# A change to a kernel

A Trainium2 kernel in raw Bass. Each change is traced through the code before it is run; then its result is given, and at the end why.

## The inputs

From the reference program:

~~~python
D_MODEL = 1024
BATCH = 1
SEQ = 256
DEPTH = 4
N_MIXERS = 3
BLOCK = 128
N_BUCKETS = 32
MAX_DISTANCE = 128
N_BIAS_CH = 16
DA_HEADS = 8
DA_QK_DIM = 64
DA_V_DIM = 2 * DA_QK_DIM
SB_HEADS = 16
SB_DIM = D_MODEL // SB_HEADS
SW_Q_HEADS = 16
SW_KV_HEADS = 4
SW_DIM = 64
SW_WINDOW = 128
D_FF = 2752
CONV_W = 3
EPS = 1e-6
NEG = -1e30
N_A = (DEPTH + 2) // 3
N_B = (DEPTH + 1) // 3
N_C = DEPTH // 3
DEPTH_2 = 1
PLE_DIM = 256
D_POOL = 512
POOL_WINDOWS = (2, 4, 8, 16)
N_POOL_GROUPS = len(POOL_WINDOWS)
POOL_GROUP = D_POOL // N_POOL_GROUPS
D_ATTN = D_MODEL - D_POOL
N_HEADS = 8
HEAD_DIM = D_ATTN // N_HEADS
MOBA_BLOCK = 256
MOBA_TOPK = 3
Q_CHUNK = 32
NUM_BUCKETS = 32
D_FF_2 = 2816
CONV_WIDTH = 3
D_IN = D_POOL + 3 * D_ATTN
_drawn_inputs = setup_inputs
def setup_inputs(seed=0):
    out = dict(first_inputs(seed))
    for name, value in second_inputs(seed + 1).items():
        if name != "x":
            out[name + "_2"] = value
    return out
def setup_inputs(seed=0):
    import zlib
    import numpy as np
    out = dict(_drawn_inputs(seed))
    spreads = {}
    factors = {'sw_sinks': 4.085, 'conv_b_2': 5.066}
    for name, (base, spread) in spreads.items():
        noise = np.random.default_rng([zlib.crc32(name.encode()), seed]).standard_normal(out[name].shape)
        drawn = base * np.exp(spread * noise) if base else spread * noise
        out[name] = __import__('jax').numpy.asarray(drawn.astype(out[name].dtype))
    for name, factor in factors.items():
        out[name] = (out[name] * factor).astype(out[name].dtype)
    return out
~~~

## The kernel

This version passes the check below. Parts that the changes do not touch are left out, as marked.

~~~python
from contextlib import ExitStack
import numpy as np
import concourse.bass as bass
import concourse.mybir as mybir
from concourse.alu_op_type import AluOpType as ALU
F32 = mybir.dt.float32
F32R = mybir.dt.float32r
ACT = mybir.ActivationFunctionType
P = 128
S = 256
QB = 128
D = 1024
DT = D // P
FT = 22
RING = 3
# ... lines 16 to 33 left out
        ("sb", 12), ("wo", 4), ("up", FT), ("down", DT),
        ("sw", 6), ("wo", 4), ("up", FT), ("down", DT),
        ("da", 12), ("wo", 4), ("up", FT), ("down", DT),
        ("mix", 9), ("wo", 4), ("up", FT), ("down", DT),
        ("gate", 4)):
    STAGES.append((_kind, _at, _count))
    _at += _count
SLOTS = 5
# ... lines 42 to 48 stand in the diff
FIRST_WEIGHTS = {}
for _kind, _first, _count in STAGES:
    FIRST_WEIGHTS[_first] = len(WEIGHTS)
    if _kind == "down":
        WEIGHTS += [_first + (UNITS * _j + UNITS - 1) // FT for _j in range(DOWN)]
    else:
        WEIGHTS += ([_first] if _kind == "gate" else []) + [_first + _j for _j in range(_count)]
CHUNKS = len(WEIGHTS)
EXP_AND_LN = 6
WINDOWS = (2, 4, 8, 16)
POOL_STEPS = sum(w.bit_length() - 1 + 4 for w in WINDOWS[:-1])
HALF = P // 2
def lambda_init(layer):
    return 0.8 - 0.6 * float(np.exp(-0.3 * layer))
def build(nc, xT, w_std, params, consts, lam, onehot, tables, pT, out):
    ctx = ExitStack()
    with ctx:
        def sb(name, shape, dt=F32):
            return ctx.enter_context(nc.sbuf_tensor(name, shape, dt))
        def sem(name):
            return ctx.enter_context(nc.semaphore(name))
# ... lines 70 to 76 left out
        act_hi, act_lo = act_both[:, :, 0, :], act_both[:, :, 1, :]
# ... lines 78 to 96 left out
        u_sb = sb("u_sb", [P, 4, S])
# ... lines 98 to 104 left out
        mixed_hi, mixed_lo = act_hi[:, FT - DT:FT, :], act_lo[:, FT - DT:FT, :]
        mix_rstd = acc[:, S:2 * S]
        cgate, cval = tmp[:, 0:3, :], tmp[:, 3:6, :]
        banks = [ctx.enter_context(nc.psum_tensor(f"bank{b}", [P, 2 * S], F32)) for b in range(8)]
        pj = banks[0:3]
        val_bank = banks[3:6]
# ... lines 111 to 118 left out
        bank_free = sem("bank_free")
# ... lines 120 to 148 left out
        xg_done = sem("xg_done")
        raw_used = sem("raw_used")
        first_scaled = sem("first_scaled")
        hf_done = sem("hf_done")
        h_hi_done = sem("h_hi_done")
        h_lo_even = sem("h_lo_even")
        h_lo_odd = sem("h_lo_odd")
# ... lines 156 to 162 stand in the diff
        act_hi_done = sem("act_hi_done")
        act_free = sem("act_free")
        stacked = sem("stacked")
        bias_in = [sem(f"bias_in{b}") for b in range(2)]
        scores_done = sem("scores_done")
        scores_taken = sem("scores_taken")
        dve_step = sem("dve_step")
        nmax_ready = sem("nmax_ready")
        sink_shift = sem("sink_shift")
        exp_done = sem("exp_done")
# ... lines 173 to 211 left out
        def param(name, k=0, width=1):
            at = PARAM[name] + k
            return par[:, bass.ds(at, width)] if not isinstance(at, int) else par[:, at:at + width]
        def gain_of(app, k):
            if app == 8:
                return both_gains[:, k:k + 1]
            if app > 8:
                return param("ffn_pre", k)
            return param(("attn_norm", "ffn_norm")[app % 2], app // 2 * DT + k)
        def is_wide(ffn, j):
# ... lines 222 to 227 stand in the diff
        def raw_count(app, k):
            return app * DT + k + 1
        def raw_engine(app, k):
            if app > 8:
                return int(k not in (1, 3, 5))
            return int(app == 0 or k >= 6 or (app % 2 and k % 2))
        def raw_lo_count(app, k):
            e = raw_engine(app, k)
            return sum(raw_engine(a, t) == e for a in range(app + 1) for t in range(DT if a < app else k + 1))
# ... lines 237 to 242 left out
        def slot_of(c0, k):
            return (c0 + k) % RING
# ... lines 245 to 300 left out
        def _(act):
# ... lines 302 to 311 left out
            def squares(name, j, source=None):
                (a, b), (to, end), n = sum_part(name, j)
# ... lines 314 to 316 left out
                if source is None:
                    source = x[:, a:b, :].rearrange("p a b -> p (a b)")
                if name == "down3":
                    act.activation(sq[:, n, S:2 * S], source, ACT.Square, scale=root_gain[:, a:a + 1])
                act.activation(sq[:, n, to:end], source, ACT.Square).then_inc(sq_ready, 1)
# ... lines 322 to 326 left out
            def rms(norm, to=rstd[:, :]):
                act.wait_ge(stat_done, norm + 1)
                chain(act.activation(to, ov[:, 0:S], ACT.Ln, bias=odd[:, 7:8], scale=1.0 / D))
                act.activation(to, to, ACT.Exp, scale=-0.5).then_inc(rstd_done, 1)
# ... lines 331 to 366 left out
            def mix_high(half, tile):
                act.wait_ge(pv_done, half + 1)
                act.copy(act_hi[:, tile, :], ov[:, 0:S]).then_inc(mix_hi, 1)
            def head_squares(half, d_half, slot):
                act.wait_ge(pv_done, half + 1)
                act.copy(u_sb[:, slot, :], ov[:, 0:S]).then_inc(head_out, 1)
                act.wait_ge(head_out, d_half + 1)
                act.activation(u_sb[:, 2 + slot, :], u_sb[:, slot, :], ACT.Square).then_inc(head_sq, 1)
            def head_rms(d_half, slot):
                act.wait_ge(head_stat, d_half + 1)
                source = ov[:, S:2 * S] if slot else sc[1][:, 0:S]
                act.activation(u_sb[:, 2 + slot, :], source, ACT.Ln, bias=odd[:, 7:8],
                               scale=1.0 / P).then_inc(head_rstd, 1)
                act.wait_ge(head_rstd, d_half * 2 + 1)
                act.activation(u_sb[:, 2 + slot, :], u_sb[:, 2 + slot, :], ACT.Exp, scale=-0.5)\
                   .then_inc(head_rstd, 1)
            def head_high(d_half, slot, tile):
                act.wait_ge(head_norm, d_half + 1)
                act.copy(act_hi[:, tile, :], u_sb[:, slot, :]).then_inc(mix_hi, 1)
            def evac_qk(c, slot, to):
                act.wait_ge(used, c + 1)
                act.mul(proj[:, 2 * to, :], pj[slot][:, 0:S], 0.125)
                act.copy(proj[:, 2 * to + 1, :], pj[slot][:, S:2 * S]).then_inc(bank_free, 1)
# ... lines 390 to 437 left out
            for kind, c0, n in STAGES:
                if kind in ("da", "sb", "sw", "mix"):
# ... lines 440 to 460 left out
                    if kind in ("da", "mix"):
# ... lines 462 to 464 left out
                        def group(i, more):
                            q, s, d, t = (i * 2 + half, i * 2 + s_half, i * 2 + d_half, i * 2 + first_tile)
                            at = i * RING + (g0 + RING)
                            if not more and not da:
                                for g in range(4):
# ... lines 470 to 473 left out
                                    bank = pj[slot_of(g0, g // 2 * 2)]
# ... lines 475 to 481 left out
                            if more and not da:
                                act.wait_ge(widest_sum, WINDOWS[-1].bit_length() + 1)
                                act.copy(act_hi[:, 16 + len(WINDOWS) - 1, :], acc[:, S:2 * S]).then_inc(widest_hi, 1)
# ... lines 485 to 534 left out
                    elif kind == "sb":
# ... lines 536 to 552 left out
                        def a_exps(b, slot):
                            act.wait_ge(cum_done, b + slot + 1)
                            bank = (sc, tp)[slot]
                            for m in range(2):
                                act.activation(probT[:, slot, m, :], bank[m][:, 0:CAUSAL], ACT.Exp)\
# ... lines 558 to 590 left out
                    else:
# ... lines 592 to 598 left out
                        act.copy(u_sb[:, 0:2, :].rearrange("p a b -> p (a b)"), pj[slot_of(c0, 1)][:, :])\
# ... lines 600 to 627 left out
                elif kind == "wo":
# ... lines 629 to 631 left out
                    last_bank = val_bank[slot_of(c0, 3)]
                    def squared(k):
# ... lines 634 to 645 left out
                        source = (last_bank[:, 0:S] if k == 4 else
                                  pj[slot_of(c0, k)][:, 0:(b - a) * S])
                        squares(name, k, source)
                        for t in range(a, b):
                            act.mul(mixed_hi[:, t, :], source[:, (t - a) * S:(t - a + 1) * S],
                                    mixed_gains[:, t:t + 1]).then_inc(mixed_high, 1)
                        for t in range(a, b):
                            done = act.mul(tmp[:, t, :], source[:, (t - a) * S:(t - a + 1) * S], param("mix_post", t))
                        if k != 3:
                            done.then_inc(bank_free, 1)
                    def raw(*tiles):
# ... lines 657 to 660 left out
                    raw(0, 1)
                    squared(1)
                    raw(2, 3)
# ... lines 664 to 666 left out
                    raw(4, 5)
                    if layer == 4:
                        squared(3)
                        raw(6)
                        squared(4)
                        raw(7)
# ... lines 673 to 678 left out
                    else:
                        squared(3)
                        raw(6)
                        squared(4)
                        raw(7)
# ... lines 684 to 687 left out
                elif kind == "up":
                    convs = 2 if ffn < 4 else 1
                    def half_step(j, c, slot):
# ... lines 691 to 693 left out
                        act.activation(cgate[:, slot, :], pj[slot][:, 0:S], ACT.Identity, bias=par[:, at + 3:at + 4],
# ... lines 695 to 697 left out
                        act.copy(cval[0:HALF, slot, :], cgate[HALF:P, slot, :])
                        act.activation(cgate[0:HALF, slot, :], cgate[0:HALF, slot, :], ACT.Silu).then_inc(gated, 1)
                    def step(j, c, slot, split):
                        if ffn < 4 and isinstance(j, int) and j == FT - 1:
                            half_step(j, c, slot)
                            return
                        n_ = j + ffn * FT
                        act.wait_ge(used, c + 1)
                        act.wait_ge(act_free, n_ + 1)
                        wide = is_wide(ffn, j)
                        if wide:
                            for bank, to in ((pj, cgate), (val_bank, cval)):
                                act.copy(to[:, slot, :], bank[slot][:, S:2 * S]).then_inc(half_out, 1)
                        for v in range(convs):
                            bank, to = ((pj, cgate), (val_bank, cval))[v]
                            at = j * 8 + (4 * v + PARAM["conv"] + ffn * FT * 8) if ffn < 4 else j * 4 + PARAM["conv2"]
# ... lines 714 to 723 stand in the diff
                                act.wait_ge(first_scaled, first_scaled_count(ffn, 2 * j + v))
                            act.activation(to[:, slot, :], source, ACT.Identity,
                                           bias=col(3), scale=col(2)).then_inc(conv_init, 1)
                        split()
                        act.wait_ge(conv_part, (j * 3 + (ffn * FT * 3 + 3)) if ffn < 4 else (j * 2 + (4 * FT * 3 + 2)))
                        act.activation(cgate[:, slot, :], cgate[:, slot, :],
                                       ACT.Silu if ffn < 4 else ACT.Gelu_apprx_tanh).then_inc(gated, 1)
# ... lines 731 to 735 left out
                elif kind == "down":
                    load_tables(EXP_AND_LN)
                    name = f"down{layer}"
                    if layer < 4:
                        act.wait_ge(act_free, RING + ffn * FT)
                        act.copy(act_hi[HALF:P, FT - 1, :], act_lo[0:HALF, FT - 1, :].bitcast(F32))\
                           .then_inc(stacked, 1)
                    for k in range(DT):
# ... lines 744 to 747 left out
                        else:
# ... lines 749 to 753 left out
                            if k == 2:
                                act.wait_ge(p_in, 16)
                                act.copy(h_hi[:, DT - 2:DT, :], u_sb[:, 0:2, :]).then_inc(p_hi, 1)
# ... lines 757 to 776 left out
        def _(dve):
# ... lines 778 to 789 left out
            def add_squares(name, j):
# ... lines 791 to 808 left out
                for k, (a, b) in enumerate(terms):
# ... lines 810 to 813 left out
                    else:
                        dve.tensor_tensor(total, a, b, ALU.add).then_inc(acc_done, 1)
            def normalise(app, norm, behind=None, every=False):
# ... lines 817 to 821 left out
                for k in range(DT):
                    dve.scalar_tensor_tensor(hf[:, k, :], x[:, k, :], gain_of(app, k), rstd[:, :],
                                             ALU.mult, ALU.mult).then_inc(hf_done, 1)
# ... lines 825 to 837 left out
            def raw_low(app, k):
                dve.wait_ge(raw_hi, raw_count(app, k))
                dve.scalar_tensor_tensor(h_lo[:, k, :], x[:, k, :], gain_of(app, k), h_hi[:, k, :].bitcast(F32),
                                         ALU.mult, ALU.subtract).then_inc(raw_lo[1], 1)
            def scaled_first(c, to, factors):
                dve.wait_ge(used, c + 1)
                for t, factor in enumerate(factors):
                    last = dve.scalar_tensor_tensor(to[:, t, :], pj[c % RING][:, t * S:t * S + S], factor,
                                                    rstd[:, :], ALU.mult, ALU.mult)
                last.then_inc(bank_free, 1)
            def take_scores(half, s_half, turn, slot, sink, banks=sc):
# ... lines 849 to 851 left out
                for m in range(2):
                    table = (act_hi, act_lo)[m]
                    for qb, (a, b, keys) in enumerate(((0, QB, QB), (QB, CAUSAL, S))):
                        n = 2 * m + qb
                        bias = table[:, 8 + slot, keys - 1::-1].bitcast(F32)
                        last = dve.tensor_tensor_reduce(prob[:, slot, m, a:b], banks[m][:, a:b],
                                                        bias, 1.0, NEG * 10,
                                                        ALU.add, ALU.max, small[:, slot, 0, n:n + 1])
                last.then_inc(scores_taken, 1)
                dve.wait_ge(scores_taken, s_half + 1)
                if sink is None:
                    dve.tensor_scalar(small[:, slot, 1, :], small[:, slot, 0, :], -1.0, None, ALU.mult)\
                       .then_inc(nmax_ready, 1)
                else:
# ... lines 866 to 870 left out
                    dve.tensor_scalar(small[:, slot, 1, :], small[:, slot, 0, :], -1.0, None, ALU.mult)\
# ... lines 872 to 874 left out
            def divide(s_half, slot, sink, base, lam_col=None):
# ... lines 876 to 882 left out
                if sink:
                    step(dve.tensor_tensor(small[:, slot, 2, :], small[:, slot, 2, :], small[:, slot, 4, :], ALU.add))
                step(dve.reciprocal(small[:, slot, 3, :], small[:, slot, 2, :]))
                spans = ((0, QB), (QB, CAUSAL))
                if lam_col is None:
                    for m in range(2):
                        for qb, (a, b) in enumerate(spans):
                            n = 2 * m + qb
                            last = dve.tensor_scalar(prob[:, slot, m, a:b], prob[:, slot, m, a:b],
                                                     small[:, slot, 3, n:n + 1], None, ALU.mult)
                else:
                    step(dve.tensor_scalar(small[:, slot, 4, 0:2], small[:, slot, 3, 2:4], lam_col, None, ALU.mult))
                    for qb, (a, b) in enumerate(spans):
                        ins = dve.tensor_scalar(prob[:, slot, 1, a:b], prob[:, slot, 1, a:b],
                                                small[:, slot, 4, qb:qb + 1], None, ALU.mult)
                    step(ins)
                    for qb, (a, b) in enumerate(spans):
                        last = dve.scalar_tensor_tensor(prob[:, slot, 0, a:b], prob[:, slot, 0, a:b],
                                                        small[:, slot, 3, qb:qb + 1], prob[:, slot, 1, a:b],
                                                        ALU.mult, ALU.add)
                last.then_inc(probs_done, 1)
                return done
            def add_normed(factor, signal, after):
                def scaled(k):
                    dve.tensor_tensor(tmp[:, k, :], tmp[:, k, :], factor, ALU.mult).then_inc(dve_step, 1)
                    steps[0] += 1
                scaled(0)
                for k in range(DT):
# ... lines 911 to 913 left out
                    dve.tensor_tensor(x[:, k, :], x[:, k, :], tmp[:, k, :], ALU.add).then_inc(signal, 1)
                    after(k)
            def mix_low(half, tile):
                dve.wait_ge(mix_hi, half + 1)
                dve.tensor_tensor(act_lo[:, tile, :], ov[:, 0:S], act_hi[:, tile, :].bitcast(F32),
                                  ALU.subtract).then_inc(mix_lo, 1)
            def head_normed(d_half, slot, da_layer):
                dve.wait_ge(head_rstd, d_half * 2 + 2)
                dve.scalar_tensor_tensor(u_sb[:, slot, :], u_sb[:, slot, :], odd[:, 4 + da_layer:5 + da_layer],
                                         u_sb[:, 2 + slot, :], ALU.mult, ALU.mult).then_inc(head_norm, 1)
            def head_low(half, slot, tile):
                dve.wait_ge(mix_hi, half + 1)
                dve.tensor_tensor(act_lo[:, tile, :], u_sb[:, slot, :], act_hi[:, tile, :].bitcast(F32),
# ... lines 927 to 957 left out
            dve.tensor_tensor(lam_prod[:, :], lam_sb[:, 0:4], lam_sb[:, 4:8], ALU.mult).then_inc(lam_dots, 1)
# ... lines 959 to 962 left out
            def first_layer(half, s_half):
                def scaled(*tiles):
                    for k in tiles:
                        dve.scalar_tensor_tensor(hf[:, k, :], x[:, k, :], gain_of(0, k), rstd[:, :],
                                                 ALU.mult, ALU.mult).then_inc(hf_done, 1)
# ... lines 968 to 980 left out
                for l in range(2):
                    dve.tensor_tensor(odd[:, 2 * l:2 * l + 1], odd[:, 2 * l + 1:2 * l + 2], odd[:, 2 * l:2 * l + 1],
                                      ALU.subtract).then_inc(dve_step, 1)
                    dve.tensor_scalar(odd[:, 4 + l:5 + l], param("subln", l), 1.0 - lambda_init(3 * l), None,
                                      ALU.mult).then_inc(dve_step, 1)
                    steps[0] += 2
                wait_step()
                for l in range(2):
                    dve.tensor_scalar(odd[:, 2 * l:2 * l + 1], odd[:, 2 * l:2 * l + 1], -lambda_init(3 * l), None,
                                      ALU.add).then_inc(dve_step, 1)
# ... lines 991 to 1002 left out
                for b in range(2):
                    dve.tensor_tensor_reduce(sq[:, 0, b * P:b * P + P], rstd[:, b * P:b * P + P], ident, 1.0, 0.0,
                                             ALU.mult, ALU.add, row_rstd[:, b:b + 1]).then_inc(row_rstd_done, 1)
# ... lines 1006 to 1018 left out
            for kind, c0, n in STAGES:
                if kind in ("da", "sb", "sw", "mix"):
# ... lines 1021 to 1031 left out
                    if kind == "mix":
# ... lines 1033 to 1036 left out
                        for k in range(DT):
                            last = dve.scalar_tensor_tensor(x[:, k, :], x[:, k, :], param("final_norm", k),
# ... lines 1039 to 1041 left out
                    if kind in ("da", "mix"):
# ... lines 1043 to 1047 left out
                        def widest_window():
# ... lines 1049 to 1063 left out
                            dve.scalar_tensor_tensor(src[:, 16:S], src[:, 16:S], 1.0 / w, u_sb[:, g, 16:S],
                                                     ALU.mult, ALU.subtract).then_inc(widest_sum, 1)
# ... lines 1066 to 1070 left out
                        def group(i, more):
# ... lines 1072 to 1075 left out
                            if not more and not da:
                                dve.wait_ge(pool_hi, 4)
                                for g in range(4):
                                    bank = pj[slot_of(g0, g // 2 * 2)]
                                    last = dve.scalar_tensor_tensor(act_lo[:, g, :], bank[:, g % 2 * S:g % 2 * S + S],
                                                                    param("pool_scale", g),
                                                                    act_hi[:, g, :].bitcast(F32),
                                                                    ALU.mult, ALU.subtract)
# ... lines 1084 to 1135 left out
                    elif kind == "sb":
                        def softplus(b, slot):
                            for m in range(2):
                                bank = (sc, tp)[slot]
                                dve.wait_ge(log_done, (b + slot) * 6 + m + 5)
                                dve.scalar_tensor_tensor(prob[:, slot, m, :], bank[m][:, 0:CAUSAL], 0.0,
                                                         prob[:, slot, m, :], ALU.max, ALU.add)\
# ... lines 1143 to 1193 left out
                elif kind == "wo":
# ... lines 1195 to 1197 left out
                    def added_to_x(k):
# ... lines 1199 to 1206 left out
                        bank = val_bank[slot_of(c0, 3)] if k == 4 else pj[slot_of(c0, k)]
                        dve.tensor_tensor(xk, bank[:, 0:(b - a) * S], xk, ALU.add)\
# ... lines 1209 to 1246 left out
                elif kind == "up":
                    def half_step(j, c, slot):
                        at = j * 8 + PARAM["conv"] + ffn * FT * 8
                        dve.wait_ge(conv_init, (j + ffn * FT) * 2 + 2)
                        dve.scalar_tensor_tensor(cgate[:, slot, 1:S], pj[slot][:, 0:S - 1], par[:, at + 1:at + 2],
                                                 cgate[:, slot, 1:S], ALU.mult, ALU.add).then_inc(conv_part, 3)
                        dve.wait_ge(conv_part, (j + ffn * FT) * 3 + 3)
                        dve.scalar_tensor_tensor(cgate[:, slot, 2:S], pj[slot][:, 0:S - 2], par[:, at:at + 1],
                                                 cgate[:, slot, 2:S], ALU.mult, ALU.add).then_inc(bank_free, 1)
                        split_to(weights_of(layer, c) + low_up(j))
                        dve.wait_ge(gated, j + ffn * FT + 1)
                        dve.tensor_tensor(cval[0:HALF, slot, :], cgate[0:HALF, slot, :], cval[0:HALF, slot, :],
                                          ALU.mult).then_inc(prod_done, 1)
                    def step(j, c, slot, split):
                        if ffn < 4 and isinstance(j, int) and j == FT - 1:
                            half_step(j, c, slot)
                            return
                        n_ = j + ffn * FT
                        convs = 2 if ffn < 4 else 1
# ... lines 1266 to 1268 left out
                        first = j < (2 if ffn < 4 else 1)
                        if first:
                            dve.wait_ge(used, c + 1)
                            if layer == 4:
                                for v, bank in enumerate((pj, val_bank)):
                                    dve.tensor_tensor(u_sb[:, v, :], bank[slot][:, S:2 * S], mix_rstd,
                                                      ALU.mult).then_inc(dve_step, 1)
                                for v, bank in enumerate((pj, val_bank)):
                                    dve.wait_ge(dve_step, steps[0] + v + 1)
                                    dve.tensor_tensor(u_sb[:, v, :], bank[slot][:, 0:S], u_sb[:, v, :],
                                                      ALU.add).then_inc(bank_free if v else dve_step, 1)
                                for v in range(2):
# ... lines 1281 to 1284 left out
                                    dve.tensor_tensor(u_sb[:, v, :], u_sb[:, v, :], rstd[:, :],
                                                      ALU.mult).then_inc(first_scaled, 1)
                                steps[0] += 3
                                dve.wait_ge(first_scaled, first_scaled_count(ffn, 1))
                            else:
                                for v, bank in enumerate((pj, val_bank)):
                                    dve.tensor_tensor(u_sb[:, 2 * j + v, :], bank[slot][:, 0:S], rstd[:, :],
                                                      ALU.mult).then_inc(first_scaled, 1)
                                split_to(weights_of(layer, c) + RING)
                        wide = is_wide(ffn, j)
# ... lines 1295 to 1304 stand in the diff
                                to[:, slot, lag:S], source(v)[:, 0:S - lag],
                                par[:, bass.ds(at + (4 * v + 2 - lag), 1)], to[:, slot, lag:S],
                                ALU.mult, ALU.add)
                        for v in range(convs):
                            dve.wait_ge(conv_init, init + (v + 1))
                            tap(v, 1).then_inc(conv_part, 1)
                        dve.wait_ge(conv_part, part + 1)
# ... lines 1312 to 1325 stand in the diff
                            if wide:
                                dve.wait_ge(bank_free, c + (RING + 1))
                            product = dve.tensor_tensor(cval[:, slot, :], source(1), cgate[:, slot, :], ALU.mult)
                            if first or wide:
                                product.then_inc(prod_done, 1)
                            else:
                                product.then_inc(bank_free, 1)
                                dve.wait_ge(bank_free, c + (RING + 1))
                                dve.memset(wait_mark[:, 0:1], 0.0).then_inc(prod_done, 1)
# ... lines 1335 to 1337 left out
                elif kind == "down":
                    name = f"down{layer}"
                    split_to(FIRST_WEIGHTS[c0] + AHEAD - 1)
                    for k in range(DT):
                        if layer < 4:
                            dve.wait_ge(used, c0 + k + 1)
                            dve.tensor_tensor(x[:, k, :], pj[slot_of(c0, k)][:, 0:S], x[:, k, :], ALU.add)\
                               .then_inc(x_main, 1)
                            dve.wait_ge(x_main, layer * DT + k + 1)
                            dve.tensor_tensor(x[:, k, :], pj[slot_of(c0, k)][:, S:2 * S], x[:, k, :], ALU.add)\
                               .then_inc(bank_free, 1)
                        else:
                            dve.wait_ge(half_out, WIDE_HALVES + k + 1)
                            dve.tensor_tensor(tmp[:, k, :], pj[slot_of(c0, k)][:, 0:S], tmp[:, k, :], ALU.add)\
# ... lines 1352 to 1356 left out
                        if layer == 4 and k == 3:
                            dve.wait_ge(p_hi, 1)
                            dve.tensor_tensor(h_lo[:, DT - 2:DT, :], u_sb[:, 0:2, :],
# ... lines 1360 to 1377 left out
                else:
                    for m, (a, b) in enumerate(OUT_TILES):
# ... lines 1380 to 1383 left out
                        dve.tensor_tensor(both, embedded[k][:, t * S:(t + b - a) * S], both, ALU.mult)\
                           .then_inc(bank_free, 1)
                        dve.wait_ge(bank_free, RING + c0 + m + 1)
                        dve.tensor_tensor(xk, xk, both, ALU.add).then_inc(out_ready, 1)
        @block.gpsimd
        def _(pool):
            def bias_dma(table, s, slot, pair, free=True):
                if free:
                    pool.wait_ge(scores_taken, s - 1)
                for m, to in enumerate((act_hi, act_lo)):
                    src = bass.AP(tensor=vec_dram, offset=pair * (2 * NVEC) + (table * 16 + m) * NVEC,
                                  ap=[[1, P], [1, S]])
                    pool.dma_start(to[:, 8 + slot, :].bitcast(F32), src).then_inc(bias_in[slot], 16)
# ... lines 1397 to 1402 left out
            def raw_low(app):
                for k in range(DT):
# ... lines 1405 to 1408 left out
                    pool.tensor_scalar(proj[:, k % 4, :], x[:, k, :], gain_of(app, k), None, ALU.mult)\
# ... lines 1410 to 1418 left out
            for t in range(2):
                pool.dma_start(u_sb[0:33, 2 * t:2 * t + 2, :].rearrange("p a b -> p (a b)")[:, 0:NVEC], onehot[t])\
# ... lines 1421 to 1424 left out
            for kind, c0, n in STAGES:
                if kind in ("da", "sw", "mix"):
# ... lines 1427 to 1439 left out
                    if kind == "mix":
                        pool.wait_ge(bank_free, RING + c0 + 2)
                        for g, w in enumerate(WINDOWS[:-1]):
                            src, k, at = u_sb[:, g, :], 1, 0
                            while k < w:
                                dst = sq[:, 0, at * S:at * S + S]
                                pool.tensor_copy(dst[:, 0:k], src[:, 0:k])
                                step(pool.tensor_tensor(dst[:, k:S], src[:, k:S], src[:, 0:S - k], ALU.add))
                                src, k, at = dst, 2 * k, 1 - at
                            dst = sq[:, 1, 0:S]
                            pool.tensor_tensor(dst[:, 0:16], src[:, 0:16], param("inv_count", 16 * g, 16), ALU.mult)
                            step(pool.tensor_scalar(dst[:, 16:S], src[:, 16:S], 1.0 / w, None, ALU.mult))
                            mean = sq[:, 1, S:2 * S]
                            step(pool.tensor_tensor(mean, dst, u_sb[:, g, :], ALU.subtract))
                            step(pool.tensor_copy(act_hi[:, 16 + g, :], mean))
                            step(pool.tensor_tensor(act_lo[:, 16 + g, :], mean,
                                                    act_hi[:, 16 + g, :].bitcast(F32), ALU.subtract))
                            if g in (1, 2):
                                bias_dma(table, s_half + g + 1, (g + 1) % 2, g + 1)
                    if kind == "da":
                        with pool.Fori(1, halves // 2) as i:
# ... lines 1461 to 1480 left out
                                pool.wait_ge(a_exp, i * 4 + (2 * slot + m + 1))
                                mask(probT, slot, m).then_inc(a_masked, 1)
                elif kind == "wo":
                    raw_low(app)
                    if layer < 4:
                        low_odd(app)
                    app += 1
# ... lines 1488 to 1504 stand in the diff
                    if layer == 4:
                        pool.dma_start(u_sb[:, 0:2, :], pT).then_inc(p_in, 16)
                    else:
                        raw_low(app)
                    layer += 1
        @block.tensor
        def _(pe):
            def product(dst, weights, moving, start=True, stop=True, shared=False):
                for k, ((wh, wl), (xh, xl)) in enumerate(zip(weights, moving)):
                    first, last = start and k == 0, stop and k == len(weights) - 1
                    pe.matmul(dst, wh, xh, start=first, stop=False, skip_group_check=shared)
# ... lines 1516 to 1518 left out
            def wide_product(bank, weights, moving, start, stop):
                for a in range(0, len(weights), 2):
                    tiles = range(a, min(a + 2, len(weights)))
                    for k in tiles:
                        pe.matmul(bank[:, 0:S], weights[k][1], moving[k][0], start=start and k == 0, stop=False,
                                  skip_group_check=True)
                    for k in tiles:
                        done = pe.matmul(bank[:, :], weights[k][0], moving[k][1], start=False,
# ... lines 1527 to 1539 left out
            def wide_outputs(slot, tile, bank):
                done = wide_product(bank, [w_tile(slot, k, 2 * P, tile * P) for k in range(DT)],
# ... lines 1542 to 1544 left out
            def first_outputs(app, sums, shared=True, raw=None, release=True):
                for k in range(DT):
                    if raw == "x" and k == 2:
                        pe.wait_ge(first_lo, 2)
                    if raw == "x" and k == 4:
                        bias_vectors()
                        pe.wait_ge(lo_ready, 1)
                    if raw == "second" and k == 4:
                        pe.wait_ge(lo_ready, 2)
                    if raw is None:
# ... lines 1555 to 1563 left out
                    if raw is None:
# ... lines 1565 to 1571 left out
                    if raw not in (None, "x", "second") and release and k < DT - 1:
                        done.then_inc(raw_used, 1)
                    if raw == "second":
# ... lines 1575 to 1579 left out
                    elif raw not in (None, "x", "raw") and k == (5 if raw == "down3" else {"d": 2, "w": 4}.get(raw[0], 5)):
                        statistic(raw)
                return done
            def pair(c, dsts, app, shared=True, raw=None, release=True):
                if raw == "x":
                    pe.wait_ge(first_lo, 1)
                    pe.wait_ge(bank_free, 1)
                elif raw == "second":
# ... lines 1588 to 1592 left out
                first_outputs(app, [(dst, lambda k, t=t: (w_tile(slot, k, 2 * P, t * P), h_tile(k), False))
                                    for t, dst in enumerate(dsts)], shared, raw, release).then_inc(used, 1)
            def project(c, slot, app=None, raw=None, release=True):
                if app is not None:
                    pair(c, (pj[slot][:, 0:S], pj[slot][:, S:2 * S]), app, raw=raw, release=release)
# ... lines 1598 to 1602 left out
            def project_part(c, tile, a, b):
                slot, bank = weight_slot(layer, c), pj[c % RING]
                if tile == 0 and a == 0:
                    chunk_ready(c)
                done = product(bank[:, tile * S:tile * S + S],
# ... lines 1608 to 1623 left out
            def out_part(c, slot, tile, a, b, dst=None, start=None):
# ... lines 1625 to 1628 left out
                done = product(pj[slot][:, tile * S:tile * S + S] if dst is None else dst,
                               [w_tile(weight_slot(layer, c), f, 2 * P, tile * P) for f in range(a, b)],
                               [(act_hi[:, f, :], act_lo[:, f, :]) for f in range(a, b)],
# ... lines 1632 to 1635 left out
            def project_tokens(c, blocks=(0, 1)):
                slot, bank = weight_slot(layer, c), pj[c % RING]
                for b in blocks:
                    for k in range(DT):
                        done = product(bank[:, b * S:(b + 1) * S], [h_tile(k, b * P, b * P + P)],
# ... lines 1641 to 1664 left out
            def two_parts(c, app):
                chunk_ready(c)
                slot, weights = slot_of(c, 0), weight_slot(layer, c)
                dsts = (pj[slot], val_bank[slot])
# ... lines 1669 to 1697 left out
            def scores(s_half, q_tile, k_tile, banks=None):
# ... lines 1699 to 1701 left out
                for m in range(2):
                    q = proj[64 * m:64 * m + 64, q_tile, :]
                    k = (u_sb[64 * m:64 * m + 64, -1 - k_tile, :] if k_tile < 0 else
# ... lines 1705 to 1714 left out
            def heads(half, slot, columns):
# ... lines 1716 to 1718 left out
                for m, a in enumerate(columns):
                    to = ov[n * m:n * m + n, :]
# ... lines 1721 to 1743 left out
            for kind, c0, n in STAGES:
                if kind in ("da", "mix"):
# ... lines 1746 to 1768 left out
                    def beside(i, more, k, part):
# ... lines 1770 to 1781 left out
                        elif k == 0:
                            bank = pj[slot_of(g0, (0, 2)[part])]
# ... lines 1784 to 1863 left out
                elif kind == "sb":
                    def sb_scores(b, slot):
                        bank = (sc, tp)[slot]
# ... lines 1867 to 2000 left out
                elif kind == "up":
                    def up(c, k):
# ... lines 2003 to 2008 left out
                        if is_wide(ffn, k):
                            wide_outputs(weights, 0, pj[slot])
                            wide_outputs(weights, 1, val_bank[slot]).then_inc(used, 1)
                            return
                        outputs(weights, 0, pj[slot][:, 0:S])
                        outputs(weights, 1, val_bank[slot][:, 0:S]).then_inc(used, 1)
# ... lines 2015 to 2028 left out
                elif kind == "down":
                    first = FIRST_WEIGHTS[c0]
# ... lines 2031 to 2033 left out
                    def down(f, a=0, b=FT):
                        pe.wait_ge(lo_ready, first + (f * FT + b - 1) // UNITS + 1)
                        if a == 0:
                            pe.wait_ge(bank_free, c0 + f + 1)
                        bank = pj[slot_of(c0, f)]
# ... lines 2039 to 2103 left out
def kernel(**inputs):
# ... lines 2105 to 2165 left out
    for name, source in (("mix_pre", "g_mix_pre_2"), ("mix_post", "g_mix_post_2"),
                         ("ffn_pre", "g_ffn_pre_2"), ("ffn_post", "g_ffn_post_2")):
# ... lines 2168 to 2177 left out
    rows = np.arange(P)
# ... lines 2179 to 2203 left out
~~~

## The check

Each version is built for the chip and then run in the instruction-level simulator with its race detector on. The run must end, and the outputs must be finite and agree with the reference within bounds. A version can fail by a data race, a semaphore race, a deadlock, NaN or inf, wrong values, a read of memory that it has not written, or a refusal by the build. The simulator fills memory that was never written with NaN and refuses most reads of bytes that still belong to an earlier tile.

## Change 1, to the kernel above

~~~diff
--- before.py
+++ after.py
@@ -42,7 +42,7 @@
 AHEAD = 5
 HIGH = 4
 RAW = 3
-WIDE_UP = (range(10, 20),) * 4 + (range(2, FT),)
+WIDE_UP = (range(3, FT - 1),) * 4 + (range(2, FT),)
 UNITS = STD // P
 DOWN = FT * DT // UNITS
 WEIGHTS = []
@@ -156,7 +156,6 @@
         conv_init = sem("conv_init")
         half_out = sem("half_out")
         half_added = sem("half_added")
-        wide_taps = sem("wide_taps")
         conv_part = sem("conv_part")
         gated = sem("gated")
         prod_done = sem("prod_done")
@@ -222,6 +221,10 @@
             return j in WIDE_UP[ffn]
         def wide_count(ffn, j):
             return sum(len(WIDE_UP[f]) for f in range(ffn)) + j - WIDE_UP[ffn][0] + 1
+        def added_count(ffn, j, v):
+            if ffn < 4:
+                return wide_count(ffn, j) * 2 - 1 + v
+            return sum(len(r) for r in WIDE_UP[:4]) + wide_count(ffn, j)
         WIDE_HALVES = 2 * sum(len(r) for r in WIDE_UP)
         def first_scaled_count(ffn, v):
             return 4 * ffn + v + 1
@@ -714,10 +717,11 @@
                             def col(k_):
                                 return par[:, bass.ds(at + k_, 1)]
                             raw = j < (2 if ffn < 4 else 1)
-                            source = u_sb[:, 2 * (j % 2) + v, :] if raw or wide else bank[slot][:, 0:S]
+                            summed = raw or (wide and ffn == 4)
+                            source = u_sb[:, 2 * (j % 2) + v, :] if summed else bank[slot][:, 0:S]
                             if wide:
-                                if v == 0:
-                                    act.wait_ge(half_added, wide_count(ffn, j))
+                                if v == 0 or ffn < 4:
+                                    act.wait_ge(half_added, added_count(ffn, j, v))
                                 else:
                                     act.wait_ge(bank_free, c + (RING + 1))
                             if raw:
@@ -1295,10 +1299,16 @@
                         if wide:
                             for v, (bank, to) in enumerate(((pj, cgate), (val_bank, cval))):
                                 dve.wait_ge(half_out, wide_count(ffn, j) * 2 - 1 + v)
-                                dve.tensor_tensor(u_sb[:, 2 * (j % 2) + v, :], bank[slot][:, 0:S], to[:, slot, :],
-                                                  ALU.add).then_inc(bank_free if v else half_added, 1)
+                                if ffn < 4:
+                                    dve.tensor_tensor(bank[slot][:, 0:S], bank[slot][:, 0:S], to[:, slot, :],
+                                                      ALU.add).then_inc(half_added, 1)
+                                else:
+                                    dve.tensor_tensor(u_sb[:, 2 * (j % 2) + v, :], bank[slot][:, 0:S], to[:, slot, :],
+                                                      ALU.add).then_inc(bank_free if v else half_added, 1)
                         def source(v):
-                            return u_sb[:, 2 * (j % 2) + v, :] if first or wide else (pj, val_bank)[v][slot][:, 0:S]
+                            if first or (wide and ffn == 4):
+                                return u_sb[:, 2 * (j % 2) + v, :]
+                            return (pj, val_bank)[v][slot][:, 0:S]
                         def tap(v, lag):
                             to = (cgate, cval)[v]
                             return dve.scalar_tensor_tensor(
@@ -1312,14 +1322,13 @@
                         tap(0, 2).then_inc(conv_part, 1)
                         if convs == 2:
                             dve.wait_ge(conv_part, part + 2)
-                            tap(1, 2).then_inc(wide_taps if wide else bank_free, 1)
+                            tap(1, 2).then_inc(bank_free, 1)
                         split()
+                        if convs == 2 and wide:
+                            return
                         dve.wait_ge(gated, n_ + 1)
                         if convs == 2:
-                            if wide:
-                                dve.wait_ge(wide_taps, wide_count(ffn, j))
-                            else:
-                                dve.wait_ge(bank_free, c + (RING + 1))
+                            dve.wait_ge(bank_free, c + (RING + 1))
                             dve.tensor_tensor(cval[:, slot, :], cgate[:, slot, :], cval[:, slot, :],
                                               ALU.mult).then_inc(prod_done, 1)
                         else:
@@ -1488,17 +1497,18 @@
                 elif kind == "up":
                     def split_act(j, c, slot):
                         n_ = j + ffn * FT
+                        if ffn < 4 and is_wide(ffn, j):
+                            pool.wait_ge(gated, n_ + 1)
+                            pool.wait_ge(bank_free, c + (RING + 1))
+                            pool.tensor_tensor(cval[:, slot, :], cgate[:, slot, :], cval[:, slot, :],
+                                               ALU.mult).then_inc(prod_done, 1)
                         pool.wait_ge(prod_done, n_ + 1)
-                        rows = slice(0, HALF if ffn < 4 and isinstance(j, int) and j == FT - 1 else P)
-                        pool.tensor_copy(act_hi[:, bass.ds(j, 1), :].squeeze(1) if not isinstance(j, int) else
-                                         act_hi[rows, j, :], cval[rows, slot, :]).then_inc(act_hi_done, 1)
+                        rows = slice(0, HALF if ffn < 4 and j == FT - 1 else P)
+                        pool.tensor_copy(act_hi[rows, j, :], cval[rows, slot, :]).then_inc(act_hi_done, 1)
                         pool.wait_ge(act_hi_done, n_ + 1)
                         pool.tensor_tensor(act_lo[rows, j, :], cval[rows, slot, :], act_hi[rows, j, :].bitcast(F32),
                                            ALU.subtract).then_inc(act_free, 1)
-                    with pool.Fori(0, n // RING) as i:
-                        for k in range(RING):
-                            split_act(i * RING + k, i * RING + (c0 + k), slot_of(c0, k))
-                    for j in range(n // RING * RING, n):
+                    for j in range(n):
                         split_act(j, c0 + j, slot_of(c0, j))
                     ffn += 1
                 elif kind == "down":
~~~

### Trace

1. The diff in order.
 - `WIDE_UP`: layers 0 to 3 go from `range(10, 20)` to `range(3, 21)`; layer 4 keeps `range(2, 22)`.
 - The semaphore `wide_taps` goes.
 - `added_count` is new, for waits on `half_added`.
 - ACT `step`: `source` for wide steps of layers 0 to 3 is now the PSUM bank, and both v wait on `half_added`.
 - DVE `step`: the wide sum is written in place into `bank[slot][:, 0:S]`, with `half_added` incremented twice.
 - DVE `source(v)` follows the same rule.
 - DVE: `tap(1, 2)` always increments `bank_free`; wide steps of layers 0 to 3 return before the gate product.
 - Pool `split_act`: it makes that product and increments `prod_done`; the `Fori` is unrolled.

2. Counts of `half_added`. Layers 0 to 3 have 18 wide steps each, two increments per step. Layer 0, j=3: `wide_count` = 1, so the waits are 1 and 2. Middle, j=10: `wide_count` = 8, waits 15 and 16. Last, j=20: 18, waits 35 and 36. Layer 1, j=3: 19, waits 37 and 38. Before layer 4 the total is 144. For layer 4, j=2: `sum` 72 plus `wide_count` 72 + 1 gives 145, which is one increment past 144. The counts agree. `half_out` still rises by two per wide step, and `wide_count * 2 - 1 + v` follows the new ranges; `WIDE_HALVES` = 2 * (72 + 20) = 184 by the same sum.

3. Is the in-place PSUM add legal and ordered? It reads one PSUM tensor and one SBUF tensor and writes F32. The Trainium skill's PSUM page allows VectorE 4-byte writes there and at most one PSUM tensor input, so both rules are met. ACT copies `bank[slot][:, S:2 * S]` and increments `half_out`; DVE waits for that count before touching the same bank. While ACT copies from `val_bank`, DVE may be in `pj`, a different bank. ACT then reads `pj[slot][:, 0:S]` only after the odd `half_added`, and `val_bank` only after the even one. The tap reads its bank after `conv_init`, which follows ACT's wait on `half_added`, so DVE's own write has landed as well. ACT's overwrite of `to` also follows DVE's read of it. No bank conflict appears.

4. Does `bank_free` keep one increment per step? Formerly the v=1 sum released it and `tap(1, 2)` went to `wide_taps`. Now both sums go to `half_added` and `tap(1, 2)` releases the bank once. The tap is the last reader of `val_bank`; `tap(0, 2)` precedes it on DVE and reads `pj`. ACT's reads precede the taps through `conv_init`. The step's total matches `c + (RING + 1)`.

5. Does the Pool product have its inputs? `pool.wait_ge(gated, n_ + 1)` covers the Silu into `cgate`, and `pool.wait_ge(bank_free, c + (RING + 1))` covers the final tap into `cval`. Both operands are SBUF, so the GpSimd ban on PSUM is not touched. ACT's reuse of the slot waits `act_free, n_ + 1`; the `down` wait `RING + ffn * FT` shows that the count starts RING ahead, so that wait stands for the split of j - 3. The slot's data is safe.

6. Who increments `prod_done` now? In layers 0 to 3, DVE does for j = 0, 1, 2, Pool for j = 3 to 20, and DVE again in `half_step` for j = 21. At the first handover, Pool reaches j=3 only after its own `prod_done` wait for j=2, so all DVE increments before it have arrived. That side closes.

7. Is the handover back from Pool to DVE ordered? Take layer 0. After j=19, `prod_done` is 20. Pool at j=20 issues its product with `.then_inc(prod_done, 1)` and then `pool.wait_ge(prod_done, 21)`. For j=21 DVE runs `half_step`: it waits `conv_init` 44, `conv_part` 66 and `gated` 22, then multiplies and increments `prod_done`. None of these waits names a Pool product of j=19 or j=20. Formerly DVE made products 20 and 21 itself, and its queue order kept the increments in sequence.

8. Could the inputs of j=21 pull in that order indirectly? `gated` 22 comes from ACT's half step. ACT's queue has passed j=20, whose Silu needs taps, not the Pool product. The slot of j=21 is that of j=18, and the `act_free` rule of ordinary steps would require only the split of j=18. PE's bank for j=21 is released by `tap(1, 2)` of j=18. DVE leaves a wide step by `return` after `split()`, so it no longer waits for `gated` there, and certainly not for Pool. Lines 691 to 693, the head of ACT's `half_step`, are left out; the slot rule needs no more than j=18 there. The body of `split_to` is left out too; its arguments count weights.

9. Consequence by number. After Pool finishes the split of j=18, `prod_done` is 19. ACT and DVE may complete j=21 while Pool still works on j=19 or j=20. DVE's increment can then make `prod_done` 20 before Pool's j=19 product ends, so Pool's `wait_ge(prod_done, 20)` is met by the wrong increment; likewise 21 for j=20. The same wait can be met by two unordered increments from different engines. The copy `act_hi[rows, j, :]` would then read `cval` without a proven finish of the product. The Trainium skill says that program order does not hold a later Pool instruction until an earlier one completes, though each core serves its own partitions.

10. Does the unrolled Pool loop break anything else? `j` is now an integer, `slot_of(c0, j)` gives the same slots, and `rows` takes HALF only at j=21. There is no cycle: Pool waits on ACT and DVE, which are at most three slots ahead of it.

11. Weighing. The PSUM sum, the counts and the bank release hold. The fault that stands is `prod_done` with increments from Pool and DVE unordered at j = 19 to 21 in each of layers 0 to 3. A semaphore check works on this lack of order, whatever the timing. A data race on `cval` or wrong values would be only a follow-on. The forecast is a semaphore race, with the hidden lines of ACT's half step as the remaining doubt.

Verdict before the run: it fails with a semaphore race (chance of passing: 17 in 100).

### Result

The version failed with a semaphore race.

~~~text
SemaphoreRace: DVE (I-4332) increments semaphore 151:prod_done from 21 to 22 and is not ordered after Pool (I-7216)'s wait for it >= 20, which can be met by Pool (I-7214) (incremented it to 20) and also by this update: on hardware the wait may pass after either.
~~~

## Trying a fix

Steps 7 and 9 found this: DVE's I-4332 is the layer 0 `half_step` product (21 to 22), I-7214 and I-7216 Pool's product and wait at j=19. A wait in `half_step` for Pool's j=20 increment orders every layer's handover and keeps the products on Pool.

~~~diff
--- before.py
+++ after.py
@@ -1260,4 +1260,5 @@
                         split_to(weights_of(layer, c) + low_up(j))
                         dve.wait_ge(gated, j + ffn * FT + 1)
+                        dve.wait_ge(prod_done, j + ffn * FT)
                         dve.tensor_tensor(cval[0:HALF, slot, :], cgate[0:HALF, slot, :], cval[0:HALF, slot, :],
                                           ALU.mult).then_inc(prod_done, 1)
~~~

With j=21 the wait asks for 21 in layer 0 and 43 in layer 1, exactly the products made before. DVE's increment then follows every increment that Pool's waits for 20 and 21 count. Pool's j=20 product needs only `gated` 21 and the last tap of j=20, both ahead of `half_step`, so no cycle is added. The remaining risk is a second fault in left-out lines, such as another count tied to `wide_taps` or the wider range. Chance of passing: 80 in 100.

The patched version passed the check.

The run confirms that the added `dve.wait_ge(prod_done, j + ffn * FT)` closes the race, and the check reports no second fault behind it; the patched version was not run on a chip. It is a cure: the order now exists in the program, and the products of j = 3 to 20 stay on Pool. DVE gives up running its j=21 product beside Pool's of 19 and 20. Making the j=21 product in Pool's `split_act` too would be another place, untested.

## Why change 1 failed

For a wait for at least a count, an increment that it did not count is safe when ordered after the wait, or after the increments that the wait counted. The message applies this rule, and the patch supplies the second kind of order. Before the change one in-order queue, DVE's, made all the products.

Harm on a chip is unclear: Pool's copy could start early, but it starts at the same partition as Pool's own product, so each core reads its own share.

The trace in hindsight. The forecast of a semaphore race was right. Step 7 decided it by finding that no wait in `half_step` names a Pool product, and step 9 carried it to the counts. Step 8 rested partly on the left-out head of ACT's `half_step` and on the unseen body of `split_to`; the message settles that neither supplies the missing order. Step 11's follow-on, a race on `cval` or wrong values, is not shown by any run.

To carry over. When some increments of a counting semaphore move to another engine, check at each handover, in both directions, that the next engine's increment is ordered after every earlier wait it could satisfy, or after the increments that such a wait counts.
